# A change to a kernel

A Trainium2 kernel in Tile. Each change is traced through the code before it is run; then its result is given, and at the end why.

## The inputs

From the reference program:

~~~python
D_MODEL = 1024
BATCH = 1
SEQ = 256
DEPTH = 1
PLE_DIM = 256
EPS = 1e-6
ROPE_THETA = 10000.0
MOBA_HEADS = 8
MOBA_HEAD_DIM = 64
MOBA_BLOCK = 256
MOBA_TOPK = 3
MOBA_Q_CHUNK = 16
MOBA_WIDTH = MOBA_HEADS * MOBA_HEAD_DIM
MLA_HEADS = 8
MLA_Q_LORA = 256
MLA_KV_LORA = 128
MLA_NOPE_DIM = 64
MLA_ROPE_DIM = 32
MLA_V_DIM = 64
MLA_QK_DIM = MLA_NOPE_DIM + MLA_ROPE_DIM
MLA_WIDTH = MLA_HEADS * MLA_V_DIM
MLA_Q_BLOCK = 128
N_EXPERTS = 32
TOP_K = 4
D_EXPERT = 1024
SWIGLU_LIMIT = 7.0
SWIGLU_ALPHA = 1.702
EXPERT_ROW_BLOCK = 128
IN_SPLITS = (MOBA_WIDTH, MOBA_WIDTH, MOBA_WIDTH, MLA_Q_LORA, MLA_KV_LORA, MLA_ROPE_DIM, D_MODEL, D_MODEL)
D_IN = 3 * MOBA_WIDTH + MLA_Q_LORA + MLA_KV_LORA + MLA_ROPE_DIM + 2 * D_MODEL
DEPTH_2 = 2
CONV_WIDTH = D_MODEL // 2
CONV_HEADS = 8
CONV_K = 3
POOL_WIDTH = D_MODEL // 2
POOL_WINDOWS = (2, 4, 8, 16)
POOL_GROUPS = len(POOL_WINDOWS)
POOL_GROUP_DIM = POOL_WIDTH // POOL_GROUPS
MIX_WIDTH = CONV_WIDTH + POOL_WIDTH
def setup_inputs(seed=0):
    out = dict(first_inputs(seed))
    for name, value in second_inputs(seed + 1).items():
        if name != "x":
            out[name + "_2"] = value
    return out
def setup_inputs(seed=0):
    import zlib
    import numpy as np
    out = dict(_drawn_inputs(seed))
    spreads = {}
    factors = {'moba_q_norm': 3.107,
     'moba_k_norm': 3.696,
     'mla_q_lat_norm': 6.933,
     'mla_kv_lat_norm': 4.156,
     'mla_q_norm': 2.918,
     'mla_k_norm': 4.051,
     'b_gate_up': 7.992,
     'b_down': 8.0,
     'g_ple': 39.664,
     'b_ada_2': 3.136,
     'g_post_2': 4.135}
    for name, (base, spread) in spreads.items():
        noise = np.random.default_rng([zlib.crc32(name.encode()), seed]).standard_normal(out[name].shape)
        drawn = base * np.exp(spread * noise) if base else spread * noise
        out[name] = __import__('jax').numpy.asarray(drawn.astype(out[name].dtype))
    for name, factor in factors.items():
        out[name] = (out[name] * factor).astype(out[name].dtype)
    return out
~~~

## The kernel

This version passes the check below. Parts that the changes do not touch are left out, as marked.

~~~python
from contextlib import ExitStack, nullcontext
import numpy as np
import concourse.bass as bass
import concourse.tile as tile
from concourse import mybir
from concourse.bass import ds
from concourse._compat import with_exitstack
F32 = mybir.dt.float32
FR = mybir.dt.float32r
BF = mybir.dt.bfloat16
I32 = mybir.dt.int32
U32 = mybir.dt.uint32
AF = mybir.ActivationFunctionType
OP = mybir.AluOpType
AX = mybir.AxisListType.X
S, D, P = 256, 1024, 128
NT, KD = S // P, D // P
H, HD, NOPE, ROPE, QK = 8, 64, 64, 32, 96
NE, DE, TOPK = 32, 1024, 4
SL = 64
NFL = NE * 3
NLIST = 16
EPS = 1e-6
NEG = -1e30
WINDOWS = (2, 4, 8, 16)
C_ID, C_TRI, C_IO, C_E, C_P = 0, 128, 256, 384, 416
C_CA, C_SA, C_CB, C_SB, C_PI, C_MASK, C_FS, C_J = 424, 488, 552, 584, 616, 680, 808, 904
C_FC = 920
C_N = 922
COLS = (("g_mix", 8), ("c_2", 8), ("mla_q_lat_norm", 2), ("mla_kv_lat_norm", 1), ("g_ffn", 8), ("g_ple", 8),
# ... lines 31 to 35 left out
V_N = _n
ROWS = (("moba_q_norm", HD), ("moba_k_norm", HD), ("mla_q_norm", QK), ("mla_k_norm", QK), ("b_router", NE))
# ... lines 38 to 41 left out
R_N = _n
def constants():
# ... lines 44 to 47 left out
    c[:, C_IO:C_IO + P] = np.tile(np.arange(SL), 2)
# ... lines 49 to 60 left out
    c[:NFL, C_FC] = np.tile(np.arange(NE), 3)
# ... lines 62 to 64 left out
    def by_part(n):
        if n == "g_rows":
            return inp["g_ffn"].reshape(2, P, 4).transpose(1, 2, 0).reshape(P, KD)
        v = inp[n].reshape(-1)
        if v.size == QK:
            v = np.concatenate([v[:NOPE], np.ones(P - NOPE, np.float32)])
        return v.reshape(-1, P).T
# ... lines 72 to 84 left out
def block_kernel(ctx: ExitStack, tc: tile.TileContext, a, out, dbg=None, ne=NE):
    nc = tc.nc
    dbg = dbg or {}
    perm = ctx.enter_context(tc.tile_pool(name="perm", bufs=1))
    work = ctx.enter_context(tc.tile_pool(name="work", bufs=2))
    psum = ctx.enter_context(tc.tile_pool(name="psum", bufs=5, space=bass.MemoryType.PSUM))
    phase, early = {}, {}
    def bank():
        return psum.tile([P, 512], F32, name="bank", tag="bank", bufs=4)
    def bulk():
        return psum.tile([P, 512], F32, name="bulk", tag="bulk", bufs=3)
    def spare():
        return psum.tile([P, 512], F32, name="spare", tag="spare", bufs=1)
    def slot(tag, n=2048, dt=F32):
        return phase["pool"].tile([P, n], dt, name=tag, tag=tag, bufs=1)
    def pair(at=None):
        if at is not None:
            return at if isinstance(at, list) else (at[:, 0:1024], at[:, 1024:2048])
        if early.get("pair"):
            return early["pair"].pop(0)
        return [phase["pool"].tile([P, 1024], FR, name=n, tag=n, bufs=phase["pairs"]) for n in ("hi", "lo")]
    def raw_slot(n=1024):
        if early.get("raw"):
            return early["raw"].pop(0)
        return phase["pool"].tile([P, 1024], F32, name="raw", tag="raw", bufs=phase["raws"])
    def ada_slot(dt=F32):
        if early.get("adr"):
            return early["adr"].pop(0)
        return phase["pool"].tile([P, 1024], dt, name="adr", tag="adr", bufs=3)
    def mid(shape, dt=F32):
        return work.tile(shape, dt, name="mid", tag="mid", bufs=8)
    def small(shape, dt=F32):
        return work.tile(shape, dt, name="small", tag="small", bufs=4)
    def tiny(shape, name, dt=F32):
        return work.tile(shape, dt, name=name, tag="tiny", bufs=14)
    def show(name, ap):
        if name in dbg:
            nc.sync.dma_start(dbg[name], ap.bitcast(F32) if ap.dtype == FR else ap)
    def mm(o, l, r, start, stop):
        nc.tensor.matmul(o, l, r, start=start, stop=stop)
    def mm3(o, l, r, start, stop):
        mm(o, l[0], r[0], start, False)
        mm(o, l[0], r[1], False, False)
        mm(o, l[1], r[0], False, stop)
    def split(raw, dst, eng=None):
        nc.scalar.copy(dst[0], raw)
        n = raw.shape[-1]
        w = n if eng is None or len(raw.shape) > 2 else min(n, 512)
        for c0 in range(0, n, w):
            cs = slice(c0, min(n, c0 + w))
            (eng or nc.vector).tensor_sub(dst[1][..., cs], raw[..., cs], dst[0][..., cs].bitcast(F32))
    def load(src, cn, size=2048, at=None):
        nk = src.shape[0] // P
        kn = min(nk, size // cn)
        parts = {}
        def piece(i):
            if i not in parts:
                raw = (at[i % len(at)] if at else raw_slot())[:, :kn * cn].rearrange("p (k n) -> p k n", k=kn)
                nc.sync.dma_start(raw, src[i * kn * P:(i + 1) * kn * P].rearrange("(k p) n -> p k n", p=P))
                parts[i] = raw
            return parts[i]
        for i in range(nk // kn if not at else min(len(at), nk // kn)):
            piece(i)
        return lambda k, c0, c1: piece(k // kn)[:, k % kn, c0:c1]
    def load_rows(src, cn, r, room, lazy=False):
        blocks = src.rearrange("(b p r) n -> b p r n", p=P, r=r)
        parts, come = {}, {}
        def fetch(raw, rows, b, j):
            raw = raw.rearrange("p (r n) -> p r n", n=cn)
            for o in range(0, raw.shape[1], rows):
                nc.sync.dma_start(raw[:, o:o + rows], blocks[b, :, j + o:j + o + rows])
            for o in range(raw.shape[1]):
                parts[b, j + o] = raw[:, o]
# ... lines 158 to 166 left out
        def get(b, j, c0, c1):
            if (b, j) not in parts:
                fetch(*come[b, j])
            return parts[b, j][:, c0:c1]
        return get
    def load_split(src, cn, order=None, room=(), eng=None, gains=None, later=None, raws=None):
        nk = src.shape[0] // P
        kn = min(nk, 1024 // cn)
        parts, room = {}, dict(room)
        for i in order or range(nk // kn):
# ... lines 177 to 181 left out
            if gains:
                g = vc(gains, i)
                nc.scalar.activation(dst[0], raw, AF.Copy, scale=g)
                later.append((nc.vector.scalar_tensor_tensor, dst[1], raw, g, dst[0].bitcast(F32), OP.mult, OP.subtract))
            else:
                split(raw, dst, eng[i] if isinstance(eng, list) else eng)
            parts[i] = [v.rearrange("p (k n) -> p k n", k=kn) for v in dst]
        return lambda k, c0, c1: tuple(v[:, k % kn, c0:c1] for v in parts[k // kn])
    X = perm.tile([P, NT, D], F32, name="X")
    XS = perm.tile([P, NT, D], F32, name="XS", tag="XS")
    bgu = perm.tile([P, 2 * DE], F32, name="bgu", tag="bg")
    p1 = tc.tile_pool(name="p1", bufs=1, reuse_waits="tile")
    phase.update(pool=p1.__enter__(), raws=5, pairs=6)
    tiles = {"adr": [ada_slot() for _ in range(3)]}
# ... lines 196 to 198 left out
    SG = [slot(s).rearrange("p (m n) -> p m n", m=8) for s in ("s6", "s7")]
    tiles["pair"] = [pair() for _ in range(6)]
    hh, hl = [slot(s, dt=FR).rearrange("p (k n) -> p k n", k=KD) for s in ("s0", "s1")]
    tiles["raw"].append(tiles["adr"].pop())
    early.update(tiles)
    VC = perm.tile([P, V_N], F32, name="VC")
    nc.scalar.dma_start(VC, a["cols"])
    w_in = a["w_in"][0]
    def vc(name, k=0, n=1):
        return VC[:, VCOL[name] + k:VCOL[name] + k + n]
    def bcol(name, k, n, w):
        return vc(name, k, n).unsqueeze(2).to_broadcast([P, n, w])
    def load_x(k0, n, room=None):
        raw = ada_slot()[:, :n * S] if room is None else room
        raw = raw.rearrange("p (k n) -> p k n", k=n)
        nc.sync.dma_start(raw, a["xT"][:, k0:k0 + n])
        for i in range(n):
            k, g = k0 + i, vc("g_mix", k0 + i)
            nc.scalar.activation(hh[:, k], raw[:, i], AF.Copy, scale=g)
            nc.vector.scalar_tensor_tensor(hl[:, k], raw[:, i], g, hh[:, k].bitcast(F32), op0=OP.mult, op1=OP.subtract)
    mhalf = perm.tile([P, 16], F32, name="mhalf")
# ... lines 220 to 222 left out
    def load_lat(k0, n):
        w = load_split(w_in[k0 * P:(k0 + n) * P, 1536:1952], 416)
        w_lat.update({k0 + i: (w, i) for i in range(n)})
# ... lines 226 to 233 left out
    XB = bgu.rearrange("p (t d) -> p t d", t=NT)
    nc.sync.dma_start(XB, x_rows)
    w_first = load_split(w_in[:, 0:256], 256)
    cst = perm.tile([P, C_N], F32, name="cst")
    nc.sync.dma_start(cst, a["cst"])
    GB = perm.tile([P, R_N], F32, name="GB")
    nc.sync.dma_start(GB, a["rows"])
    ident = cst[:, C_ID:C_ID + P]
    ones = perm.tile([P, P], F32, name="ones")
    nc.gpsimd.memset(ones, 1.0)
    onesr = perm.tile([P, P], FR, name="onesr")
    nc.gpsimd.tensor_copy(onesr, ones)
    def mean_eps(ss, n, w, eng=None):
        m = tiny([P, w], "nm")
        (eng or nc.gpsimd).tensor_scalar(m, ss, 1.0 / n, EPS, op0=OP.mult, op1=OP.add)
        return m
    def root(m):
        r = tiny(list(m.shape), "nr")
        nc.gpsimd.tensor_tensor(r, m, mhalf[:, :m.shape[1]], op=OP.pow)
        return r
    def row_rstd(src, n=D):
        ss = tiny([P, 1], "ss")
        junk = mid([P, D], BF)
        nc.scalar.activation(junk[:, :n], src, AF.Square, accum_out=ss)
        return root(mean_eps(ss, n, 1))
    QK_A = bgu.rearrange("p (t i n) -> p t i n", t=NT, i=2)
    VA, VB = [vv[:, i:i + 1024].rearrange("p (t n) -> p t n", t=NT) for i in (0, 1024)]
    yraw = XS.rearrange("p t n -> p (t n)")
    LAT = yraw[:, 0:832].rearrange("p (t n) -> p t n", t=NT)
    cT = yraw[:, 832:832 + 768].rearrange("p (k n) -> p k n", k=3)
    def hcol(t):
        return lambda k: (hh[:, k, t * P:(t + 1) * P], hl[:, k, t * P:(t + 1) * P])
    pl = [bulk() for _ in range(NT)]
    for k in range(KD):
        for t in range(NT):
            mm3(pl[t][:, :416], hcol(t)(k), w_lat[k][0](w_lat[k][1], 0, 416), k == 0, k == KD - 1)
    RS = [row_rstd(XB[:, t]) for t in range(NT)]
    for t in range(NT):
        nc.scalar.activation(LAT[:, t], pl[t][:, :416], AF.Copy, scale=RS[t])
    cact = perm.tile([P, 8], F32, name="cact")
# ... lines 274 to 276 left out
    def proj_a(dst, c0, first=None):
        for o in (0, 256):
            w = first if first and o == 0 else load_split(w_in[:, c0 + o:c0 + o + 256], 256)
            pos = [bulk(), spare() if first and o == 0 else bulk()]
            for k in range(KD):
                for t in range(NT):
                    mm3(pos[t][:, :256], hcol(t)(k), w(k, 0, 256), k == 0, k == KD - 1)
            for t in range(NT):
                nc.scalar.activation(dst[:, t, o:o + 256], pos[t][:, :256], AF.Copy, scale=RS[t])
    identb = perm.tile([P, P], BF, name="identb")
    maskb = perm.tile([P, P], BF, name="maskb")
    nc.gpsimd.tensor_copy(identb, ident)
    nc.gpsimd.tensor_copy(maskb, cst[:, C_MASK:C_MASK + P])
    def tables(T, gname, off, half_, cc, cs):
        g = GB[:, RCOL[gname] + off:RCOL[gname] + off + 2 * half_]
        for t in range(NT):
            co, si = cst[:, cc + t * half_:cc + (t + 1) * half_], cst[:, cs + t * half_:cs + (t + 1) * half_]
            nc.gpsimd.tensor_mul(T[:, t, 0, :half_], g[:, :half_], co)
            nc.gpsimd.tensor_mul(T[:, t, 0, half_:], g[:, half_:], co)
            nc.gpsimd.tensor_mul(T[:, t, 1, :half_], g[:, half_:], si)
            nc.gpsimd.tensor_scalar(T[:, t, 1, :half_], T[:, t, 1, :half_], -1.0, None, op0=OP.mult)
            nc.gpsimd.tensor_mul(T[:, t, 1, half_:], g[:, :half_], si)
        return T
    TBR = perm.tile([P, 512], F32, name="TBR", tag="TB")
    TB = [tables(TBR[:, i * 128:(i + 1) * 128].rearrange("p (t i n) -> p t i n", t=NT, i=2), n, 64, 16, C_CB, C_SB)
# ... lines 302 to 304 left out
    SP_ = perm.tile([P, NT], F32, name="SP_")
    KR = perm.tile([P, NT, ROPE], F32, name="KR")
    QKB = [v.rearrange("p (i h n) -> p i h n", i=2, h=4) for v in (QKB0, X.rearrange("p t n -> p (t n)"))]
# ... lines 308 to 330 left out
    def rope(dst, src, T, half_, eng=None):
        nh = src.shape[1]
        s = mid([P, 512])[:, :nh * 2 * half_].rearrange("p (h d) -> p h d", h=nh)
        nc.vector.tensor_mul(s[:, :, :half_], src[:, :, half_:], T[:, 1, None, :half_].to_broadcast([P, nh, half_]))
        nc.vector.tensor_mul(s[:, :, half_:], src[:, :, :half_], T[:, 1, None, half_:].to_broadcast([P, nh, half_]))
        (eng or nc.vector).tensor_mul(dst, src, T[:, 0, None, :].to_broadcast([P, nh, 2 * half_]))
        nc.vector.tensor_add(dst, dst, s)
    def head_root(src, hd, extra=None):
        ss, d = tiny([P, H], "ssh"), src.shape[2]
        for h0 in (0, 4):
            sq = mid([P, 4, d])
            nc.scalar.activation(sq, src[:, h0:h0 + 4], AF.Square)
            nc.vector.reduce_sum(ss[:, h0:h0 + 4], sq, axis=AX)
        if extra is not None:
            nc.vector.tensor_scalar(ss, ss, extra, None, op0=OP.add)
        return root(mean_eps(ss, hd, H)).unsqueeze(2)
    roots_a, marks = [], []
    def heads_b(t):
        QR = SG[t].rearrange("p m n -> p (m n)")[:, :2 * H * QK].rearrange("p (i h d) -> p i h d", i=2, h=H)
# ... lines 350 to 376 left out
    RSB = TBR[:, 256:512]
    pb = bulk()
    for t in range(NT):
        dg = work.tile([P, P], F32, name="dg", tag="dg", bufs=2)
# ... lines 381 to 383 left out
    TA = perm.tile([P, NT, 2, 2, HD], F32, name="TA", tag="TA")
# ... lines 385 to 389 left out
    QT_A = qkT[:, :2048].rearrange("p (i k n) -> p i k n", i=2, k=4)
    def heads_a(t):
        h3 = [QK_A[:, t, i].rearrange("p (h d) -> p h d", h=H) for i in range(2)]
        rs = [head_root(h3[i], HD) for i in range(2)]
        roots_a.append(nc.cur_bb.bb.instructions[-1])
        for i in range(2):
            ro = mid([P, 512])
# ... lines 397 to 399 left out
            if i == 1:
                marks.append(nc.cur_bb.bb.instructions[-1])
            pt = bank()
            for k in range(4):
# ... lines 404 to 407 left out
    def scores(hp, q_of, k_of, scale):
# ... lines 409 to 426 left out
        for t in range(NT):
            for j in range(2):
                nc.scalar.activation(prs[t][:, j], prs[t][:, j], AF.Copy, scale=ri[:, t, j:j + 1])
        marks.append(nc.cur_bb.bb.instructions[-1])
        return prs
    def values(hp, prs, Vt, dst):
        PTs = []
        for j in range(2):
            PT = mid([P, 3, P])
            PTs.append(PT)
            pt = bank()
            nc.tensor.transpose(pt[:, :P], prs[0][:, j], ident)
# ... lines 439 to 441 left out
        py = bank()
# ... lines 443 to 450 left out
    def attention(q_of, k_of, scale, Vt, room):
        dst, prev = [u.rearrange("p (k n) -> p k n", k=4) for u in pair(room)], None
        for hp in range(4):
            prs = scores(hp, q_of, k_of, scale)
            if prev:
                values(*prev)
            prev = (hp, prs, Vt, dst)
        values(*prev)
        return dst
    proj_a(VA, 1024)
    YB = attention(lambda h, t: QKB[h // 4][:QK, 0, h % 4, t * P:(t + 1) * P],
                   lambda h, n: QKB[h // 4][:QK, 1, h % 4, 0:n], QK ** -0.5, VB,
                   perm.tile([P, NT * D], FR, name="YB", tag="XS"))
    def row64(T, h, n0, n1):
        return T[(h % 2) * 64:(h % 2) * 64 + 64, h // 2, n0:n1]
    YA = attention(lambda h, t: row64(QT_A[:, 0], h, t * P, (t + 1) * P),
                   lambda h, n: row64(QT_A[:, 1], h, 0, n), HD ** -0.5, VA, slot("s3", dt=FR))
    MODC = perm.tile([P, 2, 16], F32, name="MODC")
    def ada_acc(l, c, e):
        acc = work.tile([P, 512], F32, name="acc", tag="acc", bufs=2)
# ... lines 471 to 502 left out
    def ada_cols(l, c):
        acc, pa = ada_acc(l, c, nc.vector if l or c else nc.scalar), spare()
        for j in range(4):
            mm(pa[:, j:j + 1], acc[:, j * P:(j + 1) * P], ones[:, 0:1], True, True)
        nc.vector.tensor_add(MODC[:, l, c * 4:c * 4 + 4], pa[:, 0:4], vc("b_ada_2", l * 24 + c * 4, 4))
        if c == 3:
            nc.vector.scalar_tensor_tensor(MODC[:, l, 8:16], MODC[:, l, 8:16], 1.0, vc("g_pre_2", l * 8, 8),
                                           op0=OP.add, op1=OP.mult)
    for c in range(8):
        with tc.issue_after(roots_a[-1]) if c >= 2 else nullcontext():
            w = load_split(w_in[:, 1952 + c * 256:1952 + (c + 1) * 256], 256, eng=nc.gpsimd if c >= 2 else nc.vector)
        pos = [bulk() for _ in range(2)]
        for k in range(KD):
            for j in range(2):
                mm3(pos[j][:, :S], w(k, j * P, (j + 1) * P), (hh[:, k], hl[:, k]), k == 0, k == KD - 1)
        for j in range(2):
            nc.vector.tensor_mul(SG[c // 4][:, (c % 4) * 2 + j], pos[j][:, :S], RSB)
        with tc.issue_after(marks[c]):
            ada_cols(c // 4, c % 4)
    show("MODC", MODC)
    def branch_weights(n):
        ws = [load_split(a[n][0][:, c:c + 256], 256, eng=nc.gpsimd) for c in range(0, D, 256)]
        return lambda k, c0, c1: ws[c0 // 256](k, c0 % 256, c0 % 256 + c1 - c0)
    wbb = branch_weights("w_branch_b")
    wba = branch_weights("w_branch_a")
    for m in range(0, KD, 4):
        for v in SG:
            nc.scalar.activation(v[:, m:m + 4], v[:, m:m + 4], AF.Tanh, scale=0.5)
    mh, ml = [slot(s, dt=FR).rearrange("p (k n) -> p k n", k=KD) for s in ("s0", "s1")]
    for w, y, i in ((wbb, YB, 1), (wba, YA, 0)):
        for m in range(KD):
            pa = bulk()[:, :S]
            for k in range(4):
                mm3(pa, w(k, m * P, (m + 1) * P), (y[0][:, k], y[1][:, k]), k == 0, k == 3)
            nc.vector.scalar_tensor_tensor(SG[i][:, m], SG[i][:, m], 1.0, pa, op0=OP.add, op1=OP.mult)
            if i == 0:
                ta = small([P, S])
                nc.vector.tensor_add(ta, SG[0][:, m], SG[1][:, m])
                nc.scalar.copy(mh[:, m], ta)
                nc.gpsimd.tensor_sub(ml[:, m], ta, mh[:, m].bitcast(F32))
    nc.sync.dma_start(X, x_rows)
    XS = perm.tile([P, NT, D], F32, name="XS", tag="XS")
    yraw = XS.rearrange("p t n -> p (t n)")
    wo = load_split(a["w_out"][0], D, raws={7: lambda: yraw[:, :DE]},
                    eng=[nc.vector if k in (0, 3) else nc.gpsimd for k in range(KD)])
    wr = perm.tile([P, KD, NE], F32, name="wr")
    nc.sync.dma_start(wr, a["w_router"][0].rearrange("(k p) n -> p k n", p=P))
    nc.gpsimd.tensor_mul(wr, wr, bcol("g_ffn", 0, KD, NE))
    bg = perm.tile([P, 2 * DE], FR, name="BIAS", tag="bg")
    BIAS = bg[:, :DE]
    BD = [perm.tile([P, 512], F32, name="BD", tag="TA"), perm.tile([P, 512], F32, name="BD", tag="TB")]
    for h in range(2):
        nc.scalar.dma_start(BD[h][NE:2 * NE], a["b_down"][0, :, h * 512:(h + 1) * 512])
    ONE = bg[:, DE:DE + 2 * NE].rearrange("p (e h) -> p e h", h=2)
    sel = [bg[:, DE + 256 * (i + 1):DE + 256 * (i + 1) + P].rearrange("p (h n) -> p h n", h=2) for i in range(2)]
    for h in range(2):
        nc.gpsimd.tensor_add(ONE[:, :, h], ident[:, 2 * h * NE:(2 * h + 1) * NE], ident[:, (2 * h + 1) * NE:(2 * h + 2) * NE])
    nc.scalar.dma_start(yraw[:, DE:], a["bias"])
    nc.scalar.copy(BIAS, yraw[:, DE:])
    for q in (1, 3):
        rows = slice(q * NE, (q + 1) * NE)
        nc.vector.tensor_sub(BIAS[rows], yraw[rows, DE:], BIAS[rows].bitcast(F32))
    SW = perm.tile([P, NT, 2 * NE], F32, name="SW")
    SEL, W = SW[:, :, :NE], SW[:, :, NE:]
    RM = perm.tile([P, NT, NE], F32, name="RM")
    tri = cst[:, C_TRI:C_TRI + P]
    io64 = cst[:, C_IO:C_IO + SL]
    io64d = cst[:, C_IO:C_IO + P]
    def half_T(t, h):
        pt, XT = bank(), mid([P, 4, P])
        for k in range(4):
            nc.tensor.transpose(pt[:, k * P:(k + 1) * P], X[:, t, (h * 4 + k) * P:(h * 4 + k + 1) * P], ident)
        (nc.vector.tensor_copy if h else nc.scalar.copy)(XT, pt.rearrange("p (k n) -> p k n", k=4))
        return XT
    def logits(XT, h, pl):
        for k in range(4):
            mm(pl[:, :NE], XT[:, k], wr[:, h * 4 + k], h == 0 and k == 0, h == 1 and k == 3)
    def route(t, ss, pl):
        m = tiny([P, 1], "m2")
        nc.gpsimd.tensor_scalar(m, ss[:, 1:2], 1.0 / D, ss[:, 0:1], op0=OP.mult, op1=OP.add)
        r = root(m)
        lg = tiny([P, NE], "lg")
        nc.vector.scalar_tensor_tensor(lg, pl[:, :NE], r, GB[:, RCOL["b_router"]:RCOL["b_router"] + NE],
                                       op0=OP.mult, op1=OP.add)
        top, idx, ixf = tiny([P, 8], "top"), tiny([P, 8], "idx", U32), tiny([P, TOPK], "ixf")
        nc.vector.max(out=top, in_=lg)
        nc.vector.max_index(out=idx, in_max=top, in_values=lg)
        nc.vector.tensor_copy(ixf, idx[:, :TOPK])
        eq = small([P, TOPK, NE])
        nc.vector.tensor_tensor(eq, cst[:, None, C_E:C_E + NE].to_broadcast([P, TOPK, NE]),
                                ixf.unsqueeze(2).to_broadcast([P, TOPK, NE]), op=OP.is_equal)
        nc.vector.reduce_sum(SEL[:, t], eq.rearrange("p j e -> p e j"), axis=AX)
        pc = pl[:, P:]
        mm(pc[:, :NE], tri, SEL[:, t], True, t == 0)
        if t:
            mm(pc[:, :NE], ones, SEL[:, 0], False, True)
        R = tiny([P, NE], "R")
        nc.vector.scalar_tensor_tensor(R, pc[:, :NE], 1000.0, SEL[:, t], op0=OP.add, op1=OP.mult)
        nc.vector.tensor_scalar(RM[:, t], R, -1000.0, None, op0=OP.add)
        nc.vector.tensor_scalar(XS[:, t], X[:, t], r, None, op0=OP.mult)
        nm, ex, es, ei = tiny([P, 1], "nm"), tiny([P, TOPK], "ex"), tiny([P, 1], "es"), tiny([P, 1], "ei")
        nc.gpsimd.tensor_scalar(nm, top[:, 0:1], -1.0, None, op0=OP.mult)
        nc.scalar.activation(ex, top[:, :TOPK], AF.Exp, bias=nm, accum_out=es)
        nc.vector.reciprocal(ei, es)
        nc.gpsimd.tensor_scalar(ex, ex, ei, None, op0=OP.mult)
        nc.gpsimd.tensor_mul(eq, eq, ex.unsqueeze(2).to_broadcast([P, TOPK, NE]))
        nc.vector.reduce_sum(W[:, t], eq.rearrange("p j e -> p e j"), axis=AX)
    pos = [[bulk(), bulk()], [bulk(), spare()]]
    def out_product(k, t, h):
        mm3(pos[t][h], (mh[:, k, t * P:(t + 1) * P], ml[:, k, t * P:(t + 1) * P]), wo(k, h * 512, (h + 1) * 512),
            k == 0, k == KD - 1)
    for k in range(KD // 2):
        for t in range(NT):
            for h in range(2):
                out_product(k, t, h)
    rt = []
    for t in range(NT):
        ss, XTs = tiny([P, 2], "ssr"), []
        for h in range(2):
            for k in range(KD // 2, KD):
                out_product(k, t, h)
            xv = X[:, t, h * 512:(h + 1) * 512]
            nc.vector.scalar_tensor_tensor(xv, pos[t][h], 0.5, xv, op0=OP.mult, op1=OP.add)
            nc.scalar.activation(mid([P, 512], BF), xv, AF.Square, accum_out=ss[:, h:h + 1])
            if h == 0:
                nc.gpsimd.tensor_scalar(ss[:, 0:1], ss[:, 0:1], 1.0 / D, EPS, op0=OP.mult, op1=OP.add)
            XTs.append(half_T(t, h))
            if t == 0:
                pl = pl if h else bulk()
                logits(XTs[h], h, pl)
        if t:
            route(0, *rt)
            pl = bulk()
            for h in range(2):
                logits(XTs[h], h, pl)
            route(1, ss, pl)
        rt = (ss, pl)
    show("x1", X)
    show("W", W)
    show("RM", RM)
    LST = perm.tile([P, 2, NLIST], F32, name="LST")
    LSI = perm.tile([P, NLIST + 1], I32, name="LSI")
    def further_list():
        pc = bank()
        for t in range(NT):
            mm(pc[:, :NE], ones, SEL[:, t], t == 0, t == NT - 1)
        cnt = tiny([P, NE], "cnt")
        nc.vector.tensor_copy(cnt, pc[:, :NE])
        flag = small([P, 3, NE])
        nc.vector.tensor_tensor(flag, cnt[:, None, :].to_broadcast([P, 3, NE]),
                                cst[:, C_FS:C_FS + NFL].rearrange("p (s e) -> p s e", s=3), op=OP.is_gt)
        fl = flag.rearrange("p s e -> p (s e)")
        pt = bank()
        nc.tensor.transpose(pt[:NFL, :P], fl, ident)
        flT = small([P, P])
        nc.vector.tensor_copy(flT[:NFL], pt[:NFL, :P])
        pp = bank()
        mm(pp[:NFL, 0:1], cst[:NFL, C_TRI:C_TRI + NFL], flT[:NFL, 0:1], True, True)
        mm(pp[:, 128:129], flT[:NFL], ones[:NFL, 0:1], True, True)
        pos, oh = tiny([P, 1], "pos"), tiny([P, NLIST], "oh")
        nc.vector.scalar_tensor_tensor(pos[:NFL], pp[:NFL, 0:1], 1.0, flT[:NFL, 0:1], op0=OP.add, op1=OP.mult)
        nc.vector.tensor_scalar(pos[:NFL], pos[:NFL], -1.0, None, op0=OP.add)
        nc.vector.tensor_scalar(oh[:NFL], cst[:NFL, C_J:C_J + NLIST], pos[:NFL], None, op0=OP.is_equal)
        pl = bank()
        for i in range(2):
            mm(pl[:, i * NLIST:(i + 1) * NLIST], cst[:NFL, C_FC + i:C_FC + i + 1].to_broadcast([NFL, P]), oh[:NFL], True, True)
        nc.vector.tensor_copy(LST, pl[:, :2 * NLIST].rearrange("p (i n) -> p i n", i=2))
        nc.vector.tensor_copy(LSI[:, :NLIST], pl[:, :NLIST])
        nc.vector.tensor_copy(LSI[:, NLIST:NLIST + 1], pp[:, 128:129])
    def down_biases():
        WT = small([P, NT, P])
        for t in range(NT):
            pt = bank()
            nc.tensor.transpose(pt[:2 * NE, :P], SW[:, t], ident)
            nc.vector.tensor_copy(WT[NE:2 * NE, t], pt[NE:2 * NE, :P])
            for h in range(2):
                pb = bank()
                mm(pb, WT[NE:2 * NE, t], BD[h][NE:2 * NE], True, True)
                xv = X[:, t, h * 512:(h + 1) * 512]
                nc.vector.tensor_add(xv, xv, pb)
    def places(ow, t, q):
        return ow[:, t, 0::3] if q == 0 else ow[:, t, 1:3]
    def gather(rank, wgt, q, ow):
        OH = work.tile([P, NT, SL], F32, name="OH", tag="OH", bufs=2)
        pX = bulk()
        for t in range(NT):
            nc.vector.tensor_scalar(OH[:, t], io64, rank(t), None, op0=OP.is_equal)
        for t in range(NT):
            for g in range(2):
                mm(pX[g * SL:(g + 1) * SL], OH[:, t], XS[:, t, g * 512:(g + 1) * 512], t == 0, t == NT - 1)
        XT = mid([P, 512])
        nc.scalar.copy(XT, pX)
        pt = bulk()
        for c in range(4):
            nc.tensor.transpose(pt[:, c * P:(c + 1) * P], XT[:, c::4], ident)
        XG = mid([P, 4, 2, SL])
        nc.vector.tensor_mul(XG.rearrange("p c g n -> p (c g) n"), pt.rearrange("p (k n) -> p k n", k=KD),
                             bcol("g_rows", 0, KD, SL))
        for t in range(NT):
            nc.vector.tensor_scalar(places(ow, t, q), io64d.rearrange("p (i n) -> p i n", i=2), rank(t), wgt(t),
                                    op0=OP.is_equal, op1=OP.mult)
        return XG
    def turn(ow):
        pT = bank()
        for i in range(2):
            for t in range(NT):
                nc.tensor.transpose(pT[:, (i * NT + t) * P:(i * NT + t + 1) * P],
                                    ow[:, t, 2 * i:2 * i + 2].rearrange("p c n -> p (c n)"), ident)
        OT, ws = mid([P, 2, S], FR), tiny([P, 2], "ws")
        p3_ = pT.rearrange("p (i n) -> p i n", i=2)
        nc.vector.tensor_scalar(OT, p3_, 0.0, None, op0=OP.is_gt)
        nc.vector.reduce_sum(ws, p3_, axis=AX)
        return OT, ws
    late = []
    def weights(gu_src, dn_src, room, lazy=False):
        return load_rows(gu_src, 2 * DE, 4, room, lazy), load_rows(dn_src, D, 8, lambda b: room(2), lazy)
    def expert(XG, q, biassel, gu, dn, Y, between):
        pG, pU = bank(), bank()
        for i, pb in enumerate((pG, pU)):
            mm(pb, biassel, BIAS[:, i * 512:(i + 1) * 512], True, False)
        for k in range(KD):
            b, j = k // 4, k % 4
            for i, pb in enumerate((pG, pU)):
                w = gu(b, j, i * DE, (i + 1) * DE).rearrange("p (n h j) -> p n h j", h=2, j=4)
                for h in range(2):
                    mm(pb[h * SL:(h + 1) * SL], XG[:, j, b], w[:, :, h], False, k == KD - 1)
        gu_end = nc.cur_bb.bb.instructions[-1]
        g_, u, sg = mid([P, 512]), mid([P, 512]), mid([P, 512])
        nc.vector.tensor_scalar(g_, pG, 7.0, None, op0=OP.min)
        nc.vector.tensor_scalar(u, pU, 7.0, -7.0, op0=OP.min, op1=OP.max)
        nc.scalar.activation(sg, g_, AF.Sigmoid, scale=1.702)
        nc.vector.scalar_tensor_tensor(u, u, 1.0, g_, op0=OP.add, op1=OP.mult)
        nc.vector.tensor_mul(u, u, sg)
        with tc.issue_after(gu_end):
            while late:
                late.pop()()
            OT, ws = between()
        ph = bank()
        for c in range(4):
            nc.tensor.transpose(ph[:, c * P:(c + 1) * P], u[:, c::4], ident)
        hT = mid([P, 4, P])
        nc.scalar.copy(hT, ph.rearrange("p (c n) -> p c n", c=4))
        py = bank()
        for j in range(8):
            for g in range(2):
                h = g ^ q
                mm(py[g * SL:(g + 1) * SL], hT[:, j % 4, (j // 4) * SL:(j // 4 + 1) * SL],
                   dn(0, j, h * 512, (h + 1) * 512), j == 0, j == 7)
        for g in range(2):
            h, sl = g ^ q, slice(g * SL, (g + 1) * SL)
            nc.scalar.activation(Y[sl, 0, h], py[sl], AF.Copy, scale=ws[sl, h:h + 1])
            nc.vector.scalar_tensor_tensor(Y[sl, 1, h], py[sl], ws[sl, h:h + 1], Y[sl, 0, h].bitcast(F32),
                                           op0=OP.mult, op1=OP.subtract)
        return OT, ws
    def combine(OT, Y, alone=False):
        for t in range(NT):
            for h in range(2):
                pc, sl = bulk(), slice(h * SL, (h + 1) * SL) if alone else slice(0, P)
                for i in range(2):
                    mm(pc, OT[sl, h, t * P:(t + 1) * P], Y[sl, i, h], i == 0, i == 1)
                xv = X[:, t, h * 512:(h + 1) * 512]
                nc.vector.tensor_add(xv, xv, pc)
    def ow_tile():
        return outs.tile([P, NT, 4, SL], F32, name="OW", tag="OW", bufs=2)
    def y_tile():
        return outs.tile([P, 2, 2, 512], FR, name="Y", tag="Y", bufs=1)
    def rank_of(e):
        return lambda t: RM[:, t, e:e + 1], lambda t: W[:, t, e:e + 1]
    pair_ = {}
    def static_expert(e, XG):
        q, nxt = e % 2, []
        def between():
            if e + 1 < ne:
                if q:
                    pair_["next"] = ow_tile()
                nxt.append(gather(*rank_of(e + 1), 1 - q, pair_["next" if q else "ow"]))
            return (pair_["OT"], pair_["ws"]) if q else turn(pair_["ow"])
        if q == 0:
            pair_["Y"] = y_tile()
        bs = sel[e % 2]
        nc.gpsimd.tensor_copy(bs, ONE[:, e, :, None].bitcast(F32).to_broadcast([P, 2, SL]))
        gu, dn = weights(a["w_gate_up"][0, e], a["w_down"][0, e], ring_room(e))
        pair_["OT"], pair_["ws"] = expert(XG, q, bs.rearrange("p h n -> p (h n)"), gu, dn, pair_["Y"], between)
        if q:
            OT, Y = pair_["OT"], pair_["Y"]
            if e + 1 < ne:
                late.append(lambda: combine(OT, Y))
                pair_["ow"] = pair_["next"]
            else:
                combine(OT, Y)
        return nxt[0] if nxt else None
    def further_block(j):
        ej = nc.sync.value_load(LSI[0:1, ds(j, 1)], min_val=0, max_val=NE - 1)
        es = work.tile([P, 4], F32, name="esel", bufs=1)
        nc.vector.tensor_copy(es[:, 0:1], LST[:, 0, ds(j, 1)])
        nc.vector.tensor_copy(es[:, 1:2], LST[:, 1, ds(j, 1)])
        eqe = work.tile([P, NE], F32, name="eqe", bufs=1)
        nc.vector.tensor_scalar(eqe, cst[:, C_E:C_E + NE], es[:, 0:1], None, op0=OP.is_equal)
        rw = work.tile([P, 2, NT], F32, name="rw", bufs=1)
        pick = work.tile([P, 2, NT, NE], F32, name="pick", bufs=1)
        for i, src in enumerate((RM, W)):
            nc.vector.tensor_mul(pick[:, i], src, eqe[:, None, :].to_broadcast([P, NT, NE]))
            nc.vector.reduce_sum(rw[:, i], pick[:, i], axis=AX)
        nc.vector.tensor_scalar(rw[:, 0], rw[:, 0], es[:, 1:2], None, op0=OP.subtract)
        nc.vector.tensor_mul(pick[:, 0], ONE.bitcast(F32).rearrange("p e h -> p h e"),
                             eqe[:, None, :].to_broadcast([P, 2, NE]))
        nc.vector.reduce_sum(es[:, 2:4], pick[:, 0], axis=AX)
        bs = sel[0]
        nc.vector.tensor_copy(bs, es[:, 2:4, None].to_broadcast([P, 2, SL]))
        ow, Y = ow_far, Y_far
        XG = gather(lambda t: rw[:, 0, t:t + 1], lambda t: rw[:, 1, t:t + 1], 0, ow)
        gu, dn = weights(a["w_gate_up"][0, ds(ej, 1)].rearrange("o d n -> (o d) n"),
                         a["w_down"][0, ds(ej, 1)].rearrange("o d n -> (o d) n"),
                         lambda b: [(further[i % 2][:, :2048], 1 if b < 2 else 2) for i in range(4)], lazy=True)
        OT, _ = expert(XG, 0, bs.rearrange("p h n -> p (h n)"), gu, dn, Y, lambda: turn(ow))
        combine(OT, Y, alone=True)
    p1.__exit__(None, None, None)
    outs_ = tc.tile_pool(name="outs", bufs=1, reuse_waits="tile")
    outs = outs_.__enter__()
    pair_["ow"] = ow_tile()
    ring = {}
    def ring_of(n, size):
        if ring:
            ring["pool"].__exit__(None, None, None)
        ring["pool"] = tc.tile_pool(name=f"ring{n}", bufs=1, reuse_waits="tile")
        ring.update(tiles=ring["pool"].__enter__(), n=n, size=size, next=0)
    def ring_tile():
        ring["next"] += 1
        return ring["tiles"].tile([P, ring["size"]], F32, name="raw2", tag=f"raw2_{(ring['next'] - 1) % ring['n']}")
    def ring_room(e):
        def room(b):
            rows = 8192 // (D if b == 2 else 2 * DE)
            if e < 2:
                return [(ring_tile(), rows // 2) for _ in range(2)]
            return [(ring_tile(), rows // 4 if e == ne - 1 and b else rows)]
        return room
    ready = gather(*rank_of(0), 0, pair_["ow"])
    for e in range(ne):
        if e == 0:
            ring_of(8, 4096)
        elif e == 2:
            ring_of(4, 8192)
        if e == max(ne - 2, 0):
            pr = ring_tile()
            wpp, pT_ = load(a["w_ple_proj"][0], D, at=[pr[:, :2048]]), pr[:, 2048:2560].rearrange("p (k n) -> p k n", k=2)
            nc.sync.dma_start(pT_, a["pT"])
        ready = static_expert(e, ready)
        if e == max(ne - 2, 0):
            PP = [[perm.tile([P, 512], F32, name="PP", tag=n) for n in ("TA", "TB")],
                  [work.tile([P, 512], F32, name="PP", tag="acc", bufs=2) for _ in range(2)]]
            for t in range(NT):
                for h in range(2):
                    po = spare()
                    for k in range(2):
                        mm(po, pT_[:, k, t * P:(t + 1) * P], wpp(k, h * 512, (h + 1) * 512), k == 0, k == 1)
                    nc.scalar.copy(PP[t][h], po)
        if e == min(18, ne - 1):
            down_biases()
        if e == min(22, ne - 2):
            further_list()
    ring["pool"].__exit__(None, None, None)
    outs_.__exit__(None, None, None)
    p3 = tc.tile_pool(name="p3", bufs=1, reuse_waits="tile")
    phase.update(pool=p3.__enter__(), raws=5, pairs=6)
    N_PUW = 4 * (16 + S) + 4 * S
    room = [slot("se", dt=FR), slot("Yh", dt=FR)]
    further = [slot("sd")]
    tiles = {"raw": [raw_slot() for _ in range(5)], "adr": []}
    tiles["raw"] += [ada_slot() for _ in range(3)]
    further.append(slot("sc", N_PUW))
    tiles["pair"] = [pair() for _ in range(6)]
    early.update(tiles)
    Y_far = slot("Yl", dt=FR).rearrange("p (i h n) -> p i h n", i=2, h=2)
    ow_far = slot("sb")[:, :NT * 4 * SL].rearrange("p (t c n) -> p t c n", t=NT, c=4)
    lows = []
    wg = load_split(a["w_ple_gate"][0], D, room=enumerate(room), gains="g_ple", later=lows)
    n = nc.values_load(LSI[0:1, NLIST:NLIST + 1], min_val=0, max_val=NLIST)
    with tc.If(n > 0):
        with tc.For_i(0, n, 1) as j:
            further_block(j)
    show("LSI", LSI)
    show("x2", X)
    wp = XS[:, :, 512:]
    for l in range(2):
        nc.sync.dma_start(wp[:, l].rearrange("p (g n) -> p g n", g=4), a["w_pool_2"][l].rearrange("g c d -> c g d"))
    def wide(s, dt=FR):
        return slot(s, N_PUW if s in ("sa", "sc") else 2048, dt)
    def h_pair(*ss):
        return [wide(s)[:, :2048].rearrange("p (k n) -> p k n", k=KD) for s in ss]
    def split_T(t, dst, src, scale_of=None, bias_of=None):
        ts = slice(t * P, (t + 1) * P)
        for k0 in (0, 4):
            pt = bank()
            p = pt.rearrange("p (k n) -> p k n", k=4)
            for k in range(4):
                nc.tensor.transpose(p[:, k], src(k0 + k), ident)
            turned = nc.cur_bb.bb.instructions[-1]
            hi, lo = [d[:, k0:k0 + 4, ts] for d in dst]
            if scale_of is None:
                nc.scalar.copy(hi, p)
                nc.vector.tensor_sub(lo, p, hi.bitcast(F32))
                continue
            v = mid([P, 4, P])
            for k in range(4):
                sc, bi = scale_of(k0 + k), bias_of(k0 + k)
                if k0:
                    nc.vector.tensor_scalar(v[:, k], p[:, k], sc, bi, op0=OP.mult, op1=OP.add)
                else:
                    nc.scalar.activation(v[:, k], p[:, k], AF.Identity, scale=sc, bias=bi)
            nc.scalar.copy(hi, v)
            nc.vector.tensor_sub(lo, v, hi.bitcast(F32))
        return turned
    def products(ks, f, turned, late, free=None, behind=None):
        rounds = [(k, h) for k in ks[:4] for h in range(2)] + [(k, h) for h in range(2) for k in ks[4:]]
        n = len(rounds) if free is None else free
        for k, h in rounds[:min(n, len(rounds) - late)]:
            f(k, h)
        if behind is not None:
            with tc.issue_after(behind):
                for k, h in rounds[n:-late]:
                    f(k, h)
        with tc.issue_after(turned):
            for k, h in rounds[-late:]:
                f(k, h)
    h3 = h_pair("sa", "sb")
    rs3 = []
    def low(i):
        f, lo, raw, g, hi, o0, o1 = lows[i]
        if i < 2:
            nc.gpsimd.tensor_scalar(raw, raw, g, None, op0=OP.mult)
            for c in (0, 512):
                nc.gpsimd.tensor_sub(lo[:, c:c + 512], raw[:, c:c + 512], hi[:, c:c + 512])
        else:
            f(lo, raw, g, hi, op0=o0, op1=o1)
    for i in range(4):
        low(i)
    for t in range(NT):
        split_T(t, h3, lambda k: X[:, t, k * P:(k + 1) * P])
        if t == 0:
            for i in range(4, 8):
                low(i)
        rs3.append(row_rstd(X[:, t]))
    def sum_sq(t, ss):
        return lambda h: nc.scalar.activation(mid([P, 512], BF), X[:, t, h * 512:(h + 1) * 512], AF.Square,
                                              accum_out=ss[:, h:h + 1])
    roots, halved, summed = [], [], []
    def normed(l, t, ss, hm):
        summed.append(nc.cur_bb.bb.instructions[-1])
        m, m2 = mean_eps(ss[:, 0:1], D, 1), tiny([P, 1], "m2")
        nc.gpsimd.tensor_scalar(m2, ss[:, 1:2], 1.0 / D, m, op0=OP.mult, op1=OP.add)
        r = root(m2)
        roots.append(nc.cur_bb.bb.instructions[-1])
        xs = []
        for c0 in (0, 512):
            xs.append(mid([P, 512]))
            nc.vector.tensor_scalar(xs[-1], X[:, t, c0:c0 + 512], r, None, op0=OP.mult)
        turned = split_T(t, hm, lambda k: xs[k // 4][:, (k % 4) * P:(k % 4 + 1) * P], lambda k: MODC[:, l, 8 + k:9 + k],
                         lambda k: MODC[:, l, k:k + 1])
        halved.append(nc.cur_bb.bb.instructions[-1])
        return turned
    def gates_of(l):
        room = [[(0, perm.tile([P, 2048], FR, name="more", tag="bg")), (1, [ada_slot(FR) for _ in range(2)])], [], []]
        return [load_split(a["w_in_2"][l][:, c0:c0 + 256], 256, room=room[i], eng=nc.vector if i else nc.gpsimd)
                for i, c0 in enumerate((3 * 512, 3 * 512 + 256, 5 * 512))]
    hm = h_pair("sc", "sd")
    for t in range(NT):
        ss = tiny([P, 2], "ssx")
        sq = sum_sq(t, ss)
        pos, ks = [bulk(), spare() if t else bulk()], (2, 3, 4, 5, 6, 7, 0, 1)
        def ple(k, h):
            mm3(pos[h], tuple(v[:, k, t * P:(t + 1) * P] for v in h3), wg(k, h * 512, (h + 1) * 512), k == ks[0], k == ks[-1])
        if t:
            products(ks, ple, turned, 1, 4, t0_end)
            wgs = gates_of(0)
        else:
            for k, h in [(k, h) for k in ks for h in range(2)]:
                ple(k, h)
            t0_end = nc.cur_bb.bb.instructions[-1]
        for h in range(2):
            hs, po = slice(h * 512, (h + 1) * 512), pos[h]
            sg = mid([P, 512])
            nc.scalar.activation(sg, po, AF.Sigmoid, scale=rs3[t])
            nc.vector.tensor_mul(sg, sg, PP[t][h])
            nc.vector.tensor_add(X[:, t, hs], X[:, t, hs], sg)
            sq(h)
        turned = normed(0, t, ss, hm)
    show("x3", X)
    for l in range(2):
        wi = a["w_in_2"][l]
        s_pu, s_post, s_y = (("sa", "sb", "se"), ("sc", "sd", "sb"))[l]
        G, GP = XS[:, :, :512], perm.tile([P, NT, 256], F32, name="GP", tag="TA")
        for t in range(NT):
            for dst, ws in ((G[:, t], wgs[:2]), (GP[:, t], wgs[2:])):
                n = 256 * len(ws)
                po, sg = bulk()[:, :n], mid([P, n])
                with tc.issue_after(turned) if t == 0 and len(ws) == 1 else nullcontext():
                    for o, w in enumerate(ws):
                        for k in range(KD):
                            mm3(po[:, o * 256:(o + 1) * 256], tuple(v[:, k, t * P:(t + 1) * P] for v in hm), w(k, 0, 256),
                                k == 0, k == KD - 1)
                nc.scalar.activation(sg, po, AF.Sigmoid)
                nc.vector.tensor_mul(dst, sg, po)
        def gate(dst, g, j):
            pt = bank()[:, :S]
            for t in range(NT):
                nc.tensor.transpose(pt[:, t * P:(t + 1) * P], g[:, t, j * P:(j + 1) * P], ident)
            nc.vector.tensor_mul(dst, dst, pt)
        def project(part, js=(0, 2), first=None):
            for j in js:
                c0 = part * 512 + j * P
                w = first if first and j == js[0] else load_split(wi[:, c0:c0 + 256], 256)
                pos = [bulk() for _ in range(2)]
                for k in range(KD):
                    for i in range(2):
                        mm3(pos[i][:, :S], w(k, i * P, (i + 1) * P), (hm[0][:, k], hm[1][:, k]), k == 0, k == KD - 1)
                for i in range(2):
                    yield j + i, pos[i][:, :S]
        def wcv(i, j):
            return vc("w_conv_2", l * 12 + i * 4 + j)
        PUW = wide(s_pu, F32)
        PU = PUW[:, :4 * (16 + S)].rearrange("p (j n) -> p j n", j=4)
        PW = PUW[:, 4 * (16 + S):].rearrange("p (j n) -> p j n", j=4)
        nc.gpsimd.memset(PU[:, :, :16], 0.0)
# ... lines 1026 to 1039 left out
        Y = slot(s_y).rearrange("p (k n) -> p k n", k=KD)
        Yh, Yl = [slot(s, dt=FR).rearrange("p (k n) -> p k n", k=KD) for s in ("Yh", "Yl")]
        sgs = []
        for j, po in project(5, (2,)):
            sgs.append(small([P, S]))
            nc.scalar.activation(sgs[-1], po, AF.Sigmoid)
            nc.vector.tensor_mul(sgs[-1], sgs[-1], po)
# ... lines 1047 to 1055 left out
        CU = PU[:, :, 16:]
# ... lines 1057 to 1071 left out
        GATE = post[:, 1]
# ... lines 1073 to 1085 left out
        for t in range(NT):
# ... lines 1087 to 1089 left out
            def project_out(k, h):
                mm3(pos[h], (Yh[:, k, t * P:(t + 1) * P], Yl[:, k, t * P:(t + 1) * P]), wo(k, h * 512, (h + 1) * 512),
                    k == ks[0], k == ks[-1])
# ... lines 1093 to 1099 left out
            for h in range(2):
                nc.scalar.activation(mid([P, 512], BF), pos[h], AF.Square, accum_out=ss[:, h:h + 1])
                yg.append(mid([P, 512]))
                nc.vector.tensor_mul(yg[h], pos[h], GATE[:, h * 512:(h + 1) * 512])
            m, m2 = mean_eps(ss[:, 0:1], D, 1), tiny([P, 1], "m2")
# ... lines 1105 to 1120 left out
_INS = ["x", "w_in", "w_uq", "w_ukv", "w_branch_a", "w_branch_b", "w_out", "w_router", "w_gate_up", "b_gate_up",
        "w_down", "b_down", "w_ple_gate", "w_ple_proj", "w_ada_2", "w_in_2", "w_pool_2", "w_out_2"]
def kernel(**inputs):
# ... lines 1124 to 1130 left out
    for name, v in given.items():
        arrays[f"in_{name}_dram"] = v
        args[name] = nc.dram_tensor(f"in_{name}_dram", v.shape, mybir.dt.from_np(v.dtype), kind="ExternalInput").ap()
    out = nc.dram_tensor("out_0_dram", (1, S, D), F32, kind="ExternalOutput").ap()
# ... lines 1135 to 1139 left out
~~~

## The check

Each version is built for the chip and then run in the instruction-level simulator with its race detector on. The run must end, and the outputs must be finite and agree with the reference within bounds. A version can fail by a data race, a semaphore race, a deadlock, NaN or inf, wrong values, a read of memory that it has not written, or a refusal by the build. The simulator fills memory that was never written with NaN and refuses most reads of bytes that still belong to an earlier tile. Tile gives a tile its slot at its first write; tiles of one tag take their slots in the order in which the code first writes them, while other ready work may be reordered; a deadlock over slots is found when the kernel is built. The race detector takes semaphore waits and drains, with what follows from them, as order. Queue order serves between TensorE's matmuls and transposes, except in the row-tile case below; on another engine it does not order a compute instruction's write after an earlier compute instruction's read, whatever the distance. It also counts as data races, when nothing orders them, two engines on one PSUM bank and 32-partition quadrant, reads included; two matmuls from different row tiles of one tiling mode into one bank and quadrant; and two Pool instructions in which different Q7 cores both read or both write the same 16 partitions, the cores being counted from each operand's start partition. A wait on an engine's compute instruction covers its earlier compute instructions. Most reads of SBUF or PSUM bytes last written under another tensor's name are refused, padding included.

## Change 1, to the kernel above

~~~diff
--- before.py
+++ after.py
@@ -669,9 +669,9 @@
         nc.vector.tensor_copy(LST, pl[:, :2 * NLIST].rearrange("p (i n) -> p i n", i=2))
         nc.vector.tensor_copy(LSI[:, :NLIST], pl[:, :NLIST])
         nc.vector.tensor_copy(LSI[:, NLIST:NLIST + 1], pp[:, 128:129])
-    def down_biases():
+    def down_biases(ts):
         WT = small([P, NT, P])
-        for t in range(NT):
+        for t in ts:
             pt = bank()
             nc.tensor.transpose(pt[:2 * NE, :P], SW[:, t], ident)
             nc.vector.tensor_copy(WT[NE:2 * NE, t], pt[NE:2 * NE, :P])
@@ -771,6 +771,8 @@
     pair_ = {}
     def static_expert(e, XG):
         q, nxt = e % 2, []
+        if e == ne - 1:
+            late.append(lambda: down_biases((1,)))
         def between():
             if e + 1 < ne:
                 if q:
@@ -842,12 +844,12 @@
             ring_of(8, 4096)
         elif e == 2:
             ring_of(4, 8192)
-        if e == max(ne - 2, 0):
+        if e == max(ne - 4, 0):
             pr = ring_tile()
             wpp, pT_ = load(a["w_ple_proj"][0], D, at=[pr[:, :2048]]), pr[:, 2048:2560].rearrange("p (k n) -> p k n", k=2)
             nc.sync.dma_start(pT_, a["pT"])
         ready = static_expert(e, ready)
-        if e == max(ne - 2, 0):
+        if e == max(ne - 4, 0):
             PP = [[perm.tile([P, 512], F32, name="PP", tag=n) for n in ("TA", "TB")],
                   [work.tile([P, 512], F32, name="PP", tag="acc", bufs=2) for _ in range(2)]]
             for t in range(NT):
@@ -856,8 +858,8 @@
                     for k in range(2):
                         mm(po, pT_[:, k, t * P:(t + 1) * P], wpp(k, h * 512, (h + 1) * 512), k == 0, k == 1)
                     nc.scalar.copy(PP[t][h], po)
-        if e == min(18, ne - 1):
-            down_biases()
+        if e == min(18, ne - 2):
+            down_biases((0,))
         if e == min(22, ne - 2):
             further_list()
     ring["pool"].__exit__(None, None, None)
~~~

### Trace

1. The diff, hunk by hunk.
   - `down_biases(ts)`: the loop runs over `ts`. It touches `WT` (tag "small"), bank tiles, `SW`, `BD` and `X`.
   - `static_expert`: at `e == ne - 1` a lambda `down_biases((1,))` is put on `late`.
   - The ring load of `pr` (`raw2_*`) moves from e = 30 to e = 28.
   - The `PP` block moves from e = 30 to e = 28. It touches perm tags "TA" and "TB", work tag "acc" and PSUM tag "spare".
   - `down_biases((0,))` runs at `min(18, ne - 2)` = 18 instead of `down_biases()` at 18.

2. Shapes and coverage of the split biases. With ts = (0,), `WT[NE:2 * NE, 0]` is written and then read; with ts = (1,), a new `WT` has `[..., 1]` written and read. The unwritten half is never read. `xv` is `X[:, t, ...]`, so t = 0 is added at e = 18 and t = 1 at e = 31. Each output row gets its bias once, and addition into `X` does not depend on the place. `nc.vector.tensor_copy` and `tensor_add` each take one PSUM input, which is legal. Nothing wrong arises in the arithmetic.

3. The `late` list. `combine` is appended in static_expert(29) (q = 1, 30 < 32) and popped inside expert(30). At e = 31 the list is empty, so it receives only the bias lambda, which expert(31) pops inside `with tc.issue_after(gu_end)`. The final `combine(OT, Y)` at e = 31 follows. The lambda runs exactly once, and Python scoping finds `down_biases`. That closes the question whether it is dropped.

4. Who owns "TA" and "TB"? `BD = [perm.tile([P, 512], F32, name="BD", tag="TA"), perm.tile(..., tag="TB")]`, and perm has bufs=1. `PP = [[perm.tile([P, 512], F32, name="PP", tag=n) for n in ("TA", "TB")], ...]` takes the same two slots. Its first write is `nc.scalar.copy(PP[t][h], po)`, for t = 0, h = 0 into "TA" and h = 1 into "TB". With one slot, a tile of a tag can get it only once the previous tile is released, and a release depends on all accessors of that tile.
   - Before: the last reader of `BD` was traced at e = 18 and `PP` at e = 30, so the order was natural.
   - After: `mm(pb, WT[NE:2 * NE, t], BD[h][NE:2 * NE], True, True)` for t = 1 is traced in expert(31), while `PP` is traced after expert(28). The first write of `PP[0][0]` must wait for a matmul of expert 31.

5. Could the scheduler simply push the `PP` copies after expert 31, since ready work may be reordered? That depends on whether anything between needs what the `PP` block holds. The block computes `po = spare()`, two matmuls reading `pT_` and `wpp`, then the copy. "spare" has bufs=1:
   - (t, h) = (0, 0): the matmuls fill spare; the copy waits for the release of `BD[0]`.
   - (0, 1): its first matmul needs the spare slot, which is released by the copy of (0, 0).
   - (1, 0) and (1, 1): behind that again.
   So three of the four matmul pairs, all reading `pr`, stay blocked.

6. The ring slots that `pr` holds. `ring_of(4, 8192)` at e = 2 sets next = 0 with four tags of one slot each. For e ≥ 2 `room(b)` returns one `ring_tile()`. Gate-up has 1024 rows in blocks of 4 × 128, so b = 0, 1, and down has one block of 8 × 128: three tiles per expert. Part of load_rows is left out, but the rooms are asked per block, and the count rests on that.
   - e = 2: tags 0, 1, 2; e = 3: tags 3, 0, 1.
   - e = 2 to 27: 26 × 3 = 78 tiles. `pr` at e = 28 is tile 78, tag `raw2_2`.
   - e = 28: tiles 79, 80, 81 with tags 3, 0, 1.
   - e = 29: its first tile is 82, tag `raw2_2`, the slot of `pr`.
   Whatever the exact count per expert, three more experts' weights cannot pass through four slots without reaching the tag of `pr`.

7. Closing the loop. The DMA into tile 82 (the first weights of expert 29, or at latest some weights before expert 31's gate-up) needs the release of `pr`. That needs the matmuls of (0, 1), (1, 0) and (1, 1). These need spare, hence the copy into `PP[0][0]`, hence the release of `BD[0]`, hence the t = 1 bias matmul. That one carries the `issue_after(gu_end)` edge behind expert 31's gate-up matmuls on TensorE. Expert 31's gate-up tiles are 88 and 89, on tags `raw2_0` and `raw2_1`; tile 88 needs the slot of tile 84, expert 29's down weights, which is released only after expert 29's down matmuls, and these depend on its gate-up matmuls that read tile 82. The cycle is complete and no reordering opens it, because every edge is a data, slot or NoSync edge rather than a priority. Even without that `issue_after`, `X` chains the bias add for t = 1 behind the earlier `combine` of pair 28 and 29, and the `WT` and bank tags keep first-write order with the tiles of experts 29 to 31.

8. Would the t = 1 read instead get `PP` data, a wrong value or a refused read? That would need `PP` to take the slot before `BD` is released; the release counts the late reader as an accessor. The slot stays with `BD`, and the wait is what remains.

9. Remaining places. Tag "acc" has bufs=2. Its earlier tiles from `ada_acc` (partly left out) are consumed by `ada_cols` long before e = 28, so `PP[1]` raises no conflict. Had `PP[0]` been free, moving `pr` by two experts would only shift ring tags; `pr` is 8192 wide and needs 2560. `further_list` at e = 22 reads `SEL`, untouched. The `PP` readers in the phase after the experts are unaffected.

10. Weighing. The bias arithmetic and the `late` handling hold. The slot order fails on every schedule: `PP` in "TA" waits for a reader of `BD` in expert 31, and expert 29 waits for the ring slot held by `pr`, which waits for `PP`. A deadlock over slots is found at build, before any value is computed. The forecast is a deadlock.

Verdict before the run: it deadlocks (chance of passing: 4 in 100).

### Result

The version deadlocked.

~~~text
DeadlockException: Deadlock detected!
Tile raw2_5995 (needed by I-5996, InstDMACopy from kernel.py::155) is waiting for a slot of tag 'raw2_2' of pool 'ring4' (bufs=1); all of that tag's slots are held by raw2_5847.
Tile spare_5982 (needed by I-5983, InstMatmult from kernel.py::124) is waiting for a slot of tag 'spare' (without tag= or offset=, a tile's tag is its name) of pool 'psum' (bufs=1); all of that tag's slots are held by spare_5978.
Tile PP_5974 (needed by I-5981, InstTensorCopy from kernel.py::860) is waiting for a slot of tag 'TA' of pool 'perm' (bufs=1); all of that tag's slots are held by BD_2426.
Tile raw2_6099 (needed by I-6100, InstDMACopy from kernel.py::155) is waiting for a slot of tag 'raw2_3' of pool 'ring4' (bufs=1); all of that tag's slots are held by raw2_5997.
Tile raw2_6218 (needed by I-6219, InstDMACopy from kernel.py::155) is waiting for a slot of tag 'raw2_0' of pool 'ring4' (bufs=1); all of that tag's slots are held by raw2_5999.
Tile raw2_6220 (needed by I-6221, InstDMACopy from kernel.py::155) is waiting for a slot of tag 'raw2_1' of pool 'ring4' (bufs=1); all of that tag's slots are held by raw2_6095.
If the tiles on a line above must be live at the same time, raise bufs= for their tag or give some of them another tag.
  line 1137, in kernel: with tile.TileContext(nc, schedule_with_timeline_sim=True) as tc:
~~~

## Trying a fix

Steps 4 to 7 found it: BD_2426 holds "TA" against PP_5974, spare_5978 blocks spare_5982, and raw2_5847, which is pr, blocks raw2_5995. The t = 1 biases must be traced before `PP`; expert 28's `late` list is the last such place.

~~~diff
--- before.py
+++ after.py
@@ -772,5 +772,5 @@
     def static_expert(e, XG):
         q, nxt = e % 2, []
-        if e == ne - 1:
+        if e == max(ne - 4, 0):
             late.append(lambda: down_biases((1,)))
         def between():
~~~

The last read of `BD` now lies inside expert 28, ahead of the `PP` block, so both slots come free without any weights of expert 29. The bias runs once, popped before the waiting `combine`. Its three bank tiles follow `pG` and `pU` and precede `turn`; with four slots, each is released by a vector read that waits on nothing later. No space is added. A race hidden by the deadlock remains the small risk. Chance of passing: 88 in 100.

The patched version passed the check.

The run confirms that the slot cycle is gone and that no other fault shows; the patched version was not run on a chip. The patch cures the fault and keeps the split biases and the early `PP` block. It gives up placing the t = 1 bias in expert 31. "the last such place" is wrong: a direct call between `static_expert(e, ready)` and the `PP` block at e = 28 is later. "must be traced before `PP`" is too strict as well: a read of `BD` after `PP` closes a cycle only where it depends on what the waiting `PP` block holds.

## Why change 1 failed

By the check's text, tiles of one tag are first written in code order. Where a tag has one slot, a new tile takes it only once the old tile's accessors are done, as step 4 states. With one slot per tag, `PP` waits for every read of `BD`, also one that comes later in the code. Such a later read deadlocks where it depends on what the waiting block holds, here "spare" and the ring slot of `pr`. Before the change, `down_biases()` at e = 18 read `BD` for both t, and `PP` followed at e = 30.

On a chip. The build stops while the instructions are being ordered, so no program exists and nothing reaches a chip.

The trace in hindsight. The forecast was right. Steps 4 to 7 decided it, and the ring count of step 6 agrees with the tags in the message. One aside in step 7, "`X` chains the bias add", does not bear on `BD`, which is released by matmuls; the `issue_after(gu_end)` edge and the bank order carry that part. The same sentence of step 7 is wrong about `WT`: its tag is "small", and the printed code of experts 29 to 31 writes no other tile of that tag, so `WT` adds no order there. Step 6 rested on the partly left-out `load_rows` for three tiles per expert; the message's tags fit it. Step 9 leaned on the partly left-out `ada_acc` for "acc". The patched version keeps the moves of `pr` and `PP` to e = 28 and the split of the biases, so these pass once the t = 1 read comes before `PP`.

To carry over. When a read of a tile is moved later, or the tile that takes over its single-slot tag is moved earlier, check that the last read of the old tile still comes before the new tile's first write. If not, follow which slots the waiting block holds that the late read depends on.
